# A change to a kernel

A Trainium2 kernel in raw Bass. Each change is traced through the code before it is run; then its result is given, and at the end why.

## The inputs

From the reference program:

~~~python
D_MODEL = 1024
BATCH = 1
SEQ = 256
DEPTH = 2
A_HEADS = 4
A_HEAD_DIM = 128
D_A = A_HEADS * A_HEAD_DIM
CHUNK = 128
B_GROUPS = 4
D_B = D_MODEL - D_A
B_CONV = 3
D_IN_AB = 2 * D_A + 3 * D_B
D_RNN = D_MODEL
LRU_HEADS = 8
LRU_HEAD_DIM = D_RNN // LRU_HEADS
C_CONV = 4
LRU_C = 8.0
N_GROUPS = 4
EXPERTS_PER_GROUP = 8
N_EXPERTS = N_GROUPS * EXPERTS_PER_GROUP
TOP_K = 2
D_EXPERT = 512
MOE_BLOCK = 128
N_EVEN = (DEPTH + 1) // 2
N_ODD = DEPTH // 2
EPS = 1e-6
POOL_WINDOWS = (2, 4, 8, 16)
POOL_GROUPS = len(POOL_WINDOWS)
POOL_GROUP_DIM = D_MODEL // 8
POOL_DIM = POOL_GROUPS * POOL_GROUP_DIM
POOL_WMAX = max(POOL_WINDOWS)
HEAD_DIM = 64
N_Q_HEADS = D_MODEL // 128
N_KV_HEADS = 2
GQA_GROUP = N_Q_HEADS // N_KV_HEADS
ATTN_DIM = N_Q_HEADS * HEAD_DIM
KV_DIM = N_KV_HEADS * HEAD_DIM
WINDOW = 128
BLOCK = 128
ROPE_THETA = 500000.0
ROT_DIM = HEAD_DIM // 4
N_BRANCHES = 2
IN_DIM = POOL_DIM + ATTN_DIM + 2 * KV_DIM + N_BRANCHES * D_MODEL
D_FF = 2816
def setup_inputs(seed=0):
    out = dict(first_inputs(seed))
    for name, value in second_inputs(seed + 1).items():
        if name != "x":
            out[name + "_2"] = value
    return out
def setup_inputs(seed=0):
    import zlib
    import numpy as np
    out = dict(_drawn_inputs(seed))
    spreads = {}
    factors = {'c_b_a': 8.0,
     'c_b_x': 5.849,
     'moe_b_rg': 4.089,
     'q_norm_2': 8.0,
     'k_norm_2': 8.0,
     'sinks_2': 46.118}
    for name, (base, spread) in spreads.items():
        noise = np.random.default_rng([zlib.crc32(name.encode()), seed]).standard_normal(out[name].shape)
        drawn = base * np.exp(spread * noise) if base else spread * noise
        out[name] = __import__('jax').numpy.asarray(drawn.astype(out[name].dtype))
    for name, factor in factors.items():
        out[name] = (out[name] * factor).astype(out[name].dtype)
    return out
~~~

## The kernel

This version passes the check below. Parts that the changes do not touch are left out, as marked.

~~~python
import numpy as np
import concourse.bass as bass
from concourse import mybir
from concourse.alu_op_type import AluOpType as ALU
F32 = mybir.dt.float32
I32 = mybir.dt.int32
BF16 = mybir.dt.bfloat16
F32R = mybir.dt.float32r
ACTF = mybir.ActivationFunctionType
X = mybir.AxisListType.X
P = 128
D = 1024
KD = D // P
T = 256
# ... lines 15 to 25 left out
D_FF = 2816
GF = 2
N_GRP = D_FF // P // GF
# ... lines 29 to 39 left out
EXP_F = KD * D_EXP
# ... lines 41 to 77 left out
def dense_chunks():
# ... lines 79 to 84 left out
    def rows(n, l, g):
        return lambda f: of_rows(f(n, l)[g * GF * P:(g + 1) * GF * P])
# ... lines 87 to 90 left out
    chunks = []
    chunks += [(("ab", j), wide("ab_w_in", 0, 2 * CHUNK, j), j > 0) for j in range(2)]
    chunks += [(("ab", 2 + j), cols("ab_w_in", 0, c * CHUNK), True) for j, c in enumerate((0, 1, 6, 7, 8, 9, 4, 5))]
    chunks += [(("ab", 10 + c), cols("ab_w_out", 0, c * CHUNK), True) for c in range(4)]
    chunks += [(("lru", c), cols("c_w_in", 0, (4 + c) * CHUNK), c > 0) for c in range(4)]
# ... lines 96 to 104 stand in the diff
                for kind, g in ffn_order:
                    piece = rows(w + "_down_2", l, g) if kind == "d" else cols(w + "_gu_2", l, g * CHUNK + (D_FF if kind == "u" else 0))
                    chunks.append(((s, kind, g), piece, (s, kind, g) != ("f10", "g", 0)))
                continue
            chunks += [((s, j), wide("w_in_2", l, 2 * CHUNK, j), True) for j in range(2)]
            chunks += [((s, 2 + j), cols("w_in_2", l, c * CHUNK), True) for j, c in enumerate([4, 0, 1] + list(range(5, 13)))]
# ... lines 111 to 119 left out
    def up(self, *event):
        self.n += self.step
        self.at[event] = self.n
        return self.sem
# ... lines 124 to 128 left out
    def wait_ge(self, signal, *event):
        value = signal.value(event)
        if self.seen.get(signal.name, 0) < value:
            self.seen[signal.name] = value
            self.e.wait_ge(signal.sem, value)
def build(nc, a, out, known):
    G, V, S, TE = nc.gpsimd, nc.vector, nc.scalar, nc.tensor
    PE, ACT, DVE, POOL, SP = (Waiting(e) for e in (nc.tensor, nc.scalar, nc.vector, nc.gpsimd, nc.sync))
    mm = nc.tensor.matmul
# ... lines 138 to 142 left out
    products = signal("products")
    rounded = signal("rounded")
    acted = signal("acted")
    remainder = signal("remainder")
    vec = signal("vec")
# ... lines 148 to 163 left out
    def place(name, n, dt=F32, at=None):
        if at is None:
            at = top[0]
            top[0] += (4 * n + 63) // 64 * 64
        return nc.alloc_sbuf_tensor_at(name, [P, n], dt, offset=at)[:, :], at
    def k_view(ap, n):
        return ap.rearrange("p (k n) -> p k n", n=n)
    consts, _ = place("consts", n_const)
    small, _ = place("small", n_small)
    xflat, _ = place("xT", KD * T)
    hflat, h_at = place("hT", KD * T)
    xT, hT = k_view(xflat, T), k_view(hflat, T)
    work, work_at = place("work", WORK_F)
    rinv, _ = place("rinv", T + 8)
    root_inverse, rinv, of_token = rinv, rinv[:, 0:T], rinv[:, T:T + TT]
    both = [place(n, KD)[0] for n in ("gain_both", "gain_squared")]
    most_tokens, _ = place("most_tokens", 2, I32)
    zeros, _ = place("zeros", 256, F32)
    zeros = nc.alloc_sbuf_tensor_at("zeros16", [P, 512], BF16, offset=_)[:, :]
    probe, _ = place("probe", 1)
    n_route = KD * (N_GROUPS + N_EXP)
    routers, _ = place("routers", 2 * n_route)
    w_route = [k_view(routers[:, l * n_route:(l + 1) * n_route], N_GROUPS + N_EXP) for l in range(2)]
    dense, dense_at = place("dense_ring", RING * RING_F)
    dense_ring = [dense[:, s * RING_F:(s + 1) * RING_F] for s in range(RING)]
    ring3, ring3_at = place("expert_ring_a", 3 * EXP_F)
    lent, lent_at = place("expert_ring_b", 3 * EXP_F)
    spare_place, spare_at = place("spare_place", EXP_F)
    assert top[0] <= nc.sbuf_top
    expert_ring = [m[:, s * EXP_F:(s + 1) * EXP_F] for m in (ring3, lent) for s in range(3)]
    extra = [dense[:, s * EXP_F:(s + 1) * EXP_F] for s in range(3)]
    further_places = [work[:, 0:EXP_F], spare_place]
    w_halves = [[place(f"w_{h}{i}", RING_F, F32R, where + 4 * j * RING_F)[0] for j, h in enumerate(("hi", "lo"))]
                for i, where in enumerate((lent_at, lent_at + 8 * RING_F, spare_at))]
# ... lines 198 to 205 stand in the diff
    again_done = {(l, tag): (nc.alloc_semaphore(f"pe_{tag}{l}"), nc.alloc_semaphore(f"act_{tag}{l}"),
                             nc.alloc_semaphore(f"dve_{tag}{l}"),
                             [nc.alloc_semaphore(f"matrix{s}_{tag}{l}") for s in range(RING)],
                             nc.alloc_semaphore(f"shift_{tag}{l}"))
                  for l in range(2) for tag in ("more", "rest")}
# ... lines 211 to 233 left out
    xs = k_view(wk(KD * P), P)
    y_slots = wk(D)
    silu_g, hid, hidT = ([wk(2 * P) for _ in range(2)] for _ in range(3))
# ... lines 237 to 239 left out
    lg = k_view(wk(TT * ROWS * PER_GROUP), ROWS * PER_GROUP)
    posm, gates, chosen = (k_view(wk(TT * N_EXP), N_EXP) for _ in range(3))
    one1 = k_view(wk(TT * ROWS * PER_GROUP), ROWS * PER_GROUP)
    rest_of, one2 = (k_view(m[:, 0:TT * ROWS * PER_GROUP], ROWS * PER_GROUP) for m in hid)
    gmx = k_view(wk(TT * 8), 8)
    col_of = [gmx[:, :, i:i + 1] for i in range(8)]
    row_max, row_max2, row_rank = (k_view(wk(TT * ROWS), ROWS) for _ in range(3))
# ... lines 247 to 253 left out
    square_sum, final_sum = work[:, NORM_F:NORM_F + 2 * T], work[:, NORM_F + 2 * T:NORM_F + 3 * T]
    root, mean_of = work[:, NORM_F + 3 * T:NORM_F + 4 * T + TT], final_sum
    rinv_squared = final_sum
    rinv_final = work[:, 4096:4096 + T]
    silu_f = [work[:, i * GF * T:(i + 1) * GF * T] for i in range(2)]
# ... lines 259 to 264 stand in the diff
    at[0] = 0
    heads = wk(2 * TT * U * HD, scratch)
    qk = of_tokens(heads)
    qkT = k_view(heads[:, TT * U * HD:], T)
    merged = heads[:, 0:KD * T].rearrange("p (k t) -> p k t", k=KD)
# ... lines 270 to 272 left out
    sig = k_view(wk(16 * T, scratch), T)
# ... lines 274 to 278 left out
    poolT = k_view(wk(4 * T), T)
    poolY, oT = ([k_view(m[:, j * 4 * T:(j + 1) * 4 * T], T) for j in range(2)]
                 for m in (place("poolY", 8 * T, F32R, ring3_at)[0], place("oT", 8 * T, F32R, h_at)[0]))
    v_tok = k_view(wk(TT * P), P)
# ... lines 283 to 285 left out
    y_halves = [k_view(place(f"y_{h}", KD * T, F32R, work_at + 4 * j * KD * T)[0], T) for j, h in enumerate(("hi", "lo"))]
# ... lines 287 to 292 left out
    place_of = {key: n % RING for n, key in enumerate(order)}
    halved = [key for key, _, split in chunks if split]
    early = [key for key in halved if key[0] in ("ab", "lru")]
    halves_of = {key: n % 2 for n, key in enumerate(early)} | {key: n % 3 for n, key in enumerate(halved[len(early):])}
    held_by, held_before = {}, {}
    for key in halved:
# ... lines 299 to 301 left out
    FIRST = {"ab": ("ab", 0), "lru": ("lru", 0), "f10": ("f10", "g", 0)}
# ... lines 303 to 307 left out
        return key[1] in ("d", "wp", "wa") or key[0] in AS_COLUMNS and key[1] in (0, 1)
# ... lines 309 to 321 left out
    before = dict(zip(STAGES, ["in"] + STAGES))
# ... lines 323 to 347 left out
        DVE.seen[vec.name] = vec.n
# ... lines 349 to 351 left out
    def pair(ap, q):
        return ap[:, 2 * q:2 * q + 2, :]
    whole_h = view(work, 0, KD)
    def two(b):
        return b.rearrange("p (f t) -> p f t", f=2)
# ... lines 357 to 359 left out
    def places(l):
# ... lines 361 to 371 left out
        last, after = {}, []
# ... lines 373 to 390 left out
    def pe_program(_):
        emptied = [()] * 8
        def claim(b, *by):
            if emptied[b]:
                PE.wait_ge(*emptied[b])
            emptied[b] = by
# ... lines 397 to 401 left out
        def triple(o, w, x, start, stop, **kw):
            mm(o, w[0], x[0], start=start, stop=False, **kw)
            mm(o, w[0], x[1], start=False, stop=False, **kw)
            return mm(o, w[1], x[0], start=False, stop=stop, **kw)
# ... lines 406 to 419 left out
        def tile_products(key, b, ready, x=h_halves, ks=range(KD), between=None):
            w = weights(key)
            for f in range(2):
                if f and between:
                    between()
                PE.wait_ge(remainder, key, f)
# ... lines 426 to 430 left out
        def split_products(key, b, s, between=None):
            w = weights(key)
            for f in range(2):
                if f and between:
                    between()
                PE.wait_ge(rounded, key, f)
                for k in range(KD):
                    PE.wait_ge(remainder, "h", s, k)
                    mm(bank[b + f], w[0][:, f, k, :], h_pairs[:, k, :], start=k == 0, stop=False)
                PE.wait_ge(remainder, key, f)
# ... lines 441 to 443 left out
        def token_products(key, b, s):
            w = weights(key)
            PE.wait_ge(remainder, key, 1)
            for tt in range(TT):
                for k in range(KD):
                    PE.wait_ge(remainder, "h", s, k)
# ... lines 450 to 453 left out
        def wide_products(key, b, s):
            w = [k_view(m, 2 * CHUNK) for m in w_halves[halves_of[key]]]
            for tt in range(TT):
                for k in range(KD // 2):
                    kd = key[1] * KD // 2 + k
                    PE.wait_ge(remainder, key, k // 2)
                    PE.wait_ge(remainder, "h", s, kd)
# ... lines 461 to 465 left out
        def project(s, first, ready, ks=range(KD), x=h_halves):
# ... lines 467 to 565 left out
        def whole_by_rows(key, b, ready, x):
            w = k_view(slot(key), CHUNK)
            PE.wait_ge(dense_loaded[place_of[key]], *key)
            for k in range(KD):
                PE.wait_ge(*ready(k))
                for f in range(2):
                    ins = mm(bank[b][:, f * T:(f + 1) * T], w[:, k, f * P:(f + 1) * P], x[:, k, :], start=k == f == 0, stop=False,
                             skip_group_check=True)
# ... lines 574 to 596 left out
        def moe(l):
# ... lines 598 to 613 left out
            mm(b7[:, 2 * N_EXP:3 * N_EXP], C("ones"), chosen[:, 1, :], start=False, stop=True).then_inc(
# ... lines 615 to 629 left out
        def gate_up(pr, m, matrix, ks=range(KD)):
# ... lines 631 to 659 left out
        def quad(l, qd):
# ... lines 661 to 670 left out
            for pr in range(2):
                claim(2 + pr, vec, "hid", l, qd, pr)
                for m in range(2):
# ... lines 674 to 681 left out
                    if 2 * qd + pr + m == 0:
                        gate_up(pr, m, matrix, range(KD // 2)).then_inc(products.up("gu", l, 0, 0, "half"), 1)
                        gate_up(pr, m, matrix, range(KD // 2, KD)).then_inc(products.up("gu", l, 0, 0), 1)
                        continue
                    gate_up(pr, m, matrix).then_inc(products.up("gu", l, 2 * qd + pr, m), 1)
                PE.wait_ge(vec, "hid", l, qd, pr)
                claim(4, vec, "hidT", l, qd, pr)
                transposes(4, hid[pr]).then_inc(products.up("hidT", l, qd, pr), 1)
# ... lines 690 to 701 left out
                down_pair(pr, matrix).then_inc(products.up("down", l, 2 * qd + pr), 1)
# ... lines 703 to 708 left out
        def last_up(l, pr):
# ... lines 710 to 714 left out
            ins.then_inc(products.up("gu", l, LAST_PAIR, 1), 1)
        def last_down(l, pr):
# ... lines 717 to 721 left out
            ins.then_inc(products.up("down", l, LAST_PAIR), 1)
# ... lines 723 to 728 left out
        def further(l, tag, passes):
            fp, fa, fv, fm, _ = again_done[l, tag]
            with TE.Fori(0, passes) as p:
                with TE.Fori(0, QUADS) as g:
# ... lines 733 to 739 left out
                    for pr in range(2):
# ... lines 741 to 745 left out
                        transposes(4, hid[pr]).then_inc(fp, 1)
# ... lines 747 to 750 left out
                    for q, b in enumerate((5, 0, 1, 4)):
# ... lines 752 to 754 left out
        def ffn(s):
            def gate_up_of(g):
                mean_in = ("g", 1) if s == "f10" else None
                for kind, b in GLU_BANK.items():
                    key = (s, kind[0], g)
                    for f in range(2):
                        claim(b + f, *((acted, "part") if key in AS_LOADED else (vec, "joined")), s, kind, g)
                    if key in AS_LOADED:
                        first_products(s, b)
                    else:
                        split_products(key, b, s, (lambda: square_mean(s, 7)) if key[1:] == mean_in else None)
# ... lines 766 to 795 stand in the diff
                b = 1 + j if j < 3 else 6 + j % 2
                if j < 2:
                    if j == 0:
                        claim(1, acted, "qkv", s, 0)
                        claim(2, acted, "qkv", s, 1)
# ... lines 801 to 803 left out
                elif j == 2:
                    claim(b, acted, "qkv", s, j)
                    token_products((s, j), b, s)
                else:
                    claim(b, vec, *(("u", s, j) if j < 5 else ("scaled", s, j)))
                    tile_products((s, j), b, h_of(s))
                if j == 7:
                    PE.wait_ge(vec, "rope", s)
                    for tt in range(TT):
                        for j0, j1 in ((0, 4), (4, 5)):
                            bq = 1 + 2 * tt + j0 // 4
                            claim(bq, acted, "qkT", s, tt, j0)
# ... lines 816 to 819 left out
                if j == 8:
                    PE.wait_ge(acted, "qkT", s, 1, 4)
                    for b in range(6):
                        claim(b, vec, "score", s, *((1, b) if b < 4 else (0, b - 4)))
                    for i in range(4):
                        for g in range(2):
                            r = slice(g * HD, (g + 1) * HD)
                            mm(bank[2 * g + i // 2][:, (i % 2) * 2 * P:(i % 2 + 1) * 2 * P], qkT[r, i, P:2 * P], qkT[r, 4, :],
                               start=True, stop=True)
                            ins = mm(bank[4 + g][:, i * P:(i + 1) * P], qkT[r, i, 0:P], qkT[r, 4, 0:P],
                                     start=True, stop=True)
                    ins.then_inc(products.up("scores", s), 1)
                if j == 10:
                    PE.wait_ge(dense_loaded[place_of[s, "pool_w"]], s, "pool_w")
                    wp = k_view(slot((s, "pool_w"))[:, 0:4 * P], P)
                    PE.wait_ge(pooled, "pool", s)
                    for b in range(2):
                        claim(b, remainder, "poolY", s, 2 * b + 1)
                    for g in range(4):
                        ins = mm(bank[g // 2][:, (g % 2) * T:(g % 2 + 1) * T], wp[:, g, :], poolT[:, g, :], start=True, stop=True)
                    ins.then_inc(products.up("poolY", s), 1)
            PE.wait_ge(remainder, "poolY", s, 3)
# ... lines 842 to 857 left out
            claim(4, remainder, "oT", s, 0)
            claim(5, remainder, "oT", s, 1)
            for j in range(4):
                for g in range(2):
# ... lines 862 to 864 left out
                    mm(o[:, 0:P], v[0], pT_of(0, h, 0), start=True, stop=True)
                    mm(o[:, P:2 * P], v[0], pT_of(1, h, 0), start=True, stop=False)
                    ins = mm(o[:, P:2 * P], v[1], pT_of(1, h, 1), start=False, stop=True)
# ... lines 868 to 870 left out
            PE.wait_ge(remainder, "oT", s, 1)
            for i in range(4):
                branch(s, 1, i)
            project(s, 13, lambda k: (remainder, "merged", s, k // 2), x=y_halves)
        def branch(s, br, i):
            name, x = (("wp", poolY), ("wa", oT))[br]
            c, q = divmod(i, 2)
            key = (s, name, c)
            PE.wait_ge(remainder, key, 1)
            w = [k_view(m, 512) for m in w_halves[halves_of[key]]]
            b = BRANCH_BANK[br][i]
            claim(b, vec, "merge", s, br, i)
            for f in range(2):
                for k in range(4):
                    ins = triple(bank[b][:, f * T:(f + 1) * T], [v[:, k, (2 * q + f) * P:(2 * q + f + 1) * P] for v in w],
# ... lines 886 to 891 left out
                lru()
        for l in range(2):
            ffn(f"f1{l}")
            mix(l)
            ffn(f"f2{l}")
# ... lines 897 to 903 stand in the diff
        return key, f
    def act_program(_):
        probes = [0]
        def table(function):
# ... lines 908 to 911 left out
        def hi(key, halves=(0, 1)):
            ACT.wait_ge(dense_loaded[place_of[key]], *key)
            for f in halves:
                if held_before[key]:
                    ACT.wait_ge(products, *used(held_before[key], f))
                if key[0] in ("lru", "f10"):
                    where = ("b", halves_of[key]) if halves_of[key] < 2 else ("w", 1)
                    ACT.wait_ge(products, *last_of(0 if key[0] == "lru" else 1, *where))
                S.copy(half_of(key, f, 0), tile_of(slot(key), key, f)).then_inc(rounded.up(key, f), 1)
        def square_for_tokens(s, q):
# ... lines 922 to 924 left out
            S.activation(pair(squares_of_moe, q), pair(xT, q), ACTF.Square).then_inc(acted.up("sq", s, q), 1)
        def gained(s, q):
# ... lines 927 to 929 left out
            elif s == "f10":
                ACT.wait_ge(products, *last_of(1, "b", 2))
                ACT.wait_ge(vec, "gain_both")
            elif halves_free[s]:
                ACT.wait_ge(products, *halves_free[s])
            for k in (2 * q, 2 * q + 1):
                S.activation(h_halves[0][:, k, :], xT[:, k, :], ACTF.Copy, scale=GAIN[s][:, k:k + 1]).then_inc(
                    rounded.up("h", s, k), 1)
        def whole(s, ks=range(KD)):
            for k in ks:
                ACT.wait_ge(*x_event(s, k // 2))
                if s == "f10":
                    ACT.wait_ge(vec, "gain_both")
                S.activation(whole_h[:, k, :], xT[:, k, :], ACTF.Copy, scale=GAIN[s][:, k:k + 1]).then_inc(
                    acted.up("whole", s, k), 1)
        def squares(s):
            if s in hT_free:
                ACT.wait_ge(*hT_free[s])
            elif s != "ab":
                ACT.wait_ge(products, "ms", before[s])
            for q in range(4):
                S.activation(pair(hT, q), pair(xT, q), ACTF.Square).then_inc(acted.up("sq", s, q), 1)
# ... lines 952 to 955 left out
        def ab():
# ... lines 957 to 972 left out
            for j in range(2):
                hi(("ab", 4 + j))
                ACT.wait_ge(vec, "us", j)
                S.activation(pair(ab_y, j), pair(ab_y, j), ACTF.Gelu_apprx_tanh).then_inc(acted.up("u", j), 1)
            ACT.wait_ge(products, "wsT")
            S.copy(wsT.rearrange("p h t -> p (h t)"), bank[2]).then_inc(acted.up("wsT"), 1)
# ... lines 979 to 989 left out
            for q in range(4):
                ACT.wait_ge(products, ("ab", 9), 1)
                ACT.wait_ge(vec, *(("yb", q - 2) if q > 1 else ("ya", 2 * q + 1)))
                S.copy(pair(h_halves[0], q), pair(ab_y, q)).then_inc(rounded.up("y", q), 1)
# ... lines 994 to 1005 left out
        def lru():
# ... lines 1007 to 1053 left out
            for g in range(4):
                ACT.wait_ge(vec, "factor", g)
                S.activation(pair(hT, g), pair(hT, g), ACTF.Sqrt).then_inc(acted.up("root", g), 1)
            for j in range(4):
                ACT.wait_ge(vec, "scaled_gate", j)
                S.activation(pair(lru_gate, j), pair(lru_gate, j), ACTF.Gelu_apprx_tanh).then_inc(acted.up("gelu", j), 1)
            for g in range(4):
                ACT.wait_ge(vec, "gy", g)
                ACT.wait_ge(products, ("lru", 7), 1)
                S.copy(pair(h_halves[0], g), pair(lru_gate, g)).then_inc(rounded.up("gy", g), 1)
# ... lines 1064 to 1093 left out
        def quad(l, qd):
            ACT.wait_ge(products, "gather", l, qd, 0)
            if qd:
                ACT.wait_ge(products, "gu", l, 2 * qd - 1, 1)
            S.copy(xs[:, 0:4, :].rearrange("p k c -> p (k c)"), bank[0]).then_inc(acted.up("xs", l, qd), 1)
# ... lines 1099 to 1101 left out
            S.copy(spread, bank[5][:, 0:T]).then_inc(acted.up("spread", l, qd), 1)
            for pr in range(2):
                ACT.wait_ge(products, "gu", l, 2 * qd + pr, 1)
                if qd:
                    ACT.wait_ge(vec, "hid", l, qd - 1, pr)
                silu_of(pr).then_inc(acted.up("silu", l, qd, pr), 1)
            ACT.wait_ge(products, "down", l, 2 * qd + 1)
            S.copy(y_slots[:, 0:512], bank[6]).then_inc(acted.up("y", l, qd), 1)
# ... lines 1110 to 1115 left out
        def further(l, tag, passes):
            fp, fa, fv, _, _ = again_done[l, tag]
            with S.Fori(0, passes) as p:
                with S.Fori(0, QUADS) as g:
                    it = p * QUADS + g
                    S.wait_ge(fp, it * 10 + 1)
                    S.copy(xs[:, 0:4, :].rearrange("p k c -> p (k c)"), bank[0]).then_inc(fa, 1)
                    S.wait_ge(fp, it * 10 + 3)
                    S.copy(spread, bank[5][:, 0:T]).then_inc(fa, 1)
# ... lines 1125 to 1128 left out
                    S.copy(y_slots[:, 0:512], bank[6]).then_inc(fa, 1)
                    S.wait_ge(fv, it * 14 + 14)
        def ffn(s):
            if s == "f10":
                whole(s)
            hi((s, "u", 0))
            if s == "f10":
# ... lines 1136 to 1138 left out
            def part(kind, n):
                b = GLU_BANK[kind]
                ACT.wait_ge(products, (s, kind[0], n), 1)
                if (s, kind, n) == ("f10", "gate", 0):
                    ins = S.copy(silu_f[0], bank[b])
                else:
                    if n > (s == "f10" and kind == "gate"):
                        ACT.wait_ge(vec, "joined", s, kind, n - 1)
                    ins = S.copy(two(part_f[kind]), ps[:, b:b + 2, T:2 * T])
                ins.then_inc(acted.up("part", s, kind, n), 1)
            def silu(n):
                ACT.wait_ge(vec, "gate", s, n)
# ... lines 1151 to 1159 stand in the diff
            hi((s, "u", 1))
            part("up", 0)
# ... lines 1162 to 1180 stand in the diff
                for q in range(4):
                    gained(after, q)
                squares(after)
        def rms_final():
            ACT.wait_ge(vec, "mean_of")
# ... lines 1186 to 1208 left out
        def mix(l):
            s = f"m{l}"
            hi((s, 1))
            coming = [(s, j) for j in range(2, 13)] + [(s, "wp", 0), (s, "wp", 1)]
            for j in range(13):
                if j == 10:
                    for b in range(2):
# ... lines 1216 to 1219 left out
                        ins.then_inc(rounded.up("poolY", s, b), 1)
                if j not in (10, 11):
                    hi(coming[j])
# ... lines 1223 to 1251 left out
            for b in (0, 2, 4):
                ACT.wait_ge(products, "pT", s, b)
                S.copy(pT[:, 4 * b * P:4 * (b + 1) * P], bank[PT_BANK[b]]).then_inc(acted.up("pT", s, b), 1)
            hi((s, "wa", 0))
            for q in range(2):
                ACT.wait_ge(products, "oT", s)
                S.copy(oT[0][:, 2 * q:2 * q + 2, :], two(bank[4 + q])).then_inc(rounded.up("oT", s, q), 1)
            hi((s, "wa", 1))
            hi((s, 13))
            for q in range(4):
# ... lines 1262 to 1264 left out
                S.copy(pair(y_halves[0], q), pair(merged, q)).then_inc(rounded.up("merged", s, q), 1)
# ... lines 1266 to 1275 left out
    def dve_program(_):
        def lo(key, halves=(0, 1)):
            for f in halves:
                DVE.wait_ge(rounded, key, f)
                V.tensor_tensor(half_of(key, f, 1), tile_of(slot(key), key, f), half_of(key, f, 0).bitcast(F32),
                                ALU.subtract).then_inc(remainder.up(key, f), 1)
        def lo_pair(event, halves, src, q):
            DVE.wait_ge(rounded, *event)
            V.tensor_tensor(pair(halves[1], q), pair(src, q), pair(halves[0], q).bitcast(F32),
                            ALU.subtract).then_inc(remainder.up(*event), 1)
        def less(s, q):
            for k in (2 * q, 2 * q + 1):
                DVE.wait_ge(rounded, "h", s, k)
                DVE.wait_ge(*x_event(s, q))
                V.scalar_tensor_tensor(h_halves[1][:, k, :], xT[:, k, :], GAIN[s][:, k:k + 1], h_halves[0][:, k, :].bitcast(F32),
                                       ALU.mult, ALU.subtract).then_inc(remainder.up("h", s, k), 1)
# ... lines 1292 to 1304 left out
        def add_to_x(s, q, b, scale):
            if s == "f10":
                DVE.wait_ge(vec, "x_final", 2 * q + 1)
            xs_ = xflat[:, q * 2 * T:(q + 1) * 2 * T]
            V.scalar_tensor_tensor(xs_, bank[b], scale, xs_, ALU.mult, ALU.add).then_inc(vec.up("x", s, q), 1)
        def project(s, first, ahead, scale):
            for j in range(4):
# ... lines 1312 to 1317 left out
                else:
                    for k in (2 * j, 2 * j + 1):
                        DVE.wait_ge(vec, "x", s, j)
                        V.tensor_scalar(hT[:, k, :], xT[:, k, :], GAIN[after_of(s)][:, k:k + 1], None, ALU.mult).then_inc(
# ... lines 1322 to 1329 left out
        def ab():
# ... lines 1331 to 1344 left out
            for j, b in enumerate((3, 4)):
                DVE.wait_ge(products, ("ab", 2 + j), 1)
                V.tensor_tensor(pair(ab_y, j), two(bank[b]), over_tiles(rinv), ALU.mult).then_inc(vec.up("us", j), 1)
# ... lines 1348 to 1375 left out
            V.tensor_tensor(pair(ab_y, 2), two(bank[3]), pair(ab_acc, 0), ALU.mult).then_inc(vec.up("yb", 0), 1)
# ... lines 1377 to 1388 left out
            V.tensor_tensor(pair(ab_y, 3), two(bank[4]), pair(ab_acc, 1), ALU.mult).then_inc(vec.up("yb", 1), 1)
# ... lines 1390 to 1417 left out
        def lru():
# ... lines 1419 to 1439 left out
            def factors(g):
                DVE.wait_ge(acted, "tanh", g, 1)
                DVE.wait_ge(vec, "xr", 2 * g + 1)
                V.scalar_tensor_tensor(pair(lru_bx, g), pair(lru_bx, g), 1.0, pair(lru_xr, g), ALU.add, ALU.mult).then_inc(
                    vec.up("input", g), 1)
            def more_factors(g):
                DVE.wait_ge(acted, "ra", g)
                DVE.wait_ge(vec, "input", g)
                V.tensor_tensor(pair(lru_xr, g), pair(lru_ra, g), pair(lru_ra, g), ALU.mult).then_inc(
                    vec.up("ra_squared", g), 1)
                DVE.wait_ge(vec, "ra_squared", g)
                V.scalar_tensor_tensor(pair(hT, g), pair(lru_xr, g), 1.0, pair(hT, g), ALU.add, ALU.mult).then_inc(
                    vec.up("factor", g), 1)
            def gated(g):
                DVE.wait_ge(acted, "gelu", g)
                DVE.wait_ge(vec, "scan", 2 * g + 1)
                V.tensor_tensor(pair(lru_gate, g), pair(lru_gate, g), pair(lru_xr, g), ALU.mult).then_inc(vec.up("gy", g), 1)
            def scaled_gate(j):
                DVE.wait_ge(products, ("lru", 4 + j), 1)
                V.tensor_tensor(pair(lru_gate, j), two(bank[4 + j]), over_tiles(rinv), ALU.mult).then_inc(
# ... lines 1460 to 1582 left out
        def quad(l, qd):
# ... lines 1584 to 1597 left out
            if qd:
                DVE.wait_ge(products, "gu", l, 2 * qd - 1, 1)
            V.tensor_copy(xs[:, 4:8, :].rearrange("p k c -> p (k c)"), bank[1]).then_inc(vec.up("xs", l, qd), 1)
            for pr in range(2):
# ... lines 1602 to 1604 left out
                hid_of(pr).then_inc(vec.up("hid", l, qd, pr), 1)
                DVE.wait_ge(products, "hidT", l, qd, pr)
                if qd:
                    DVE.wait_ge(products, "down", l, 2 * (qd - 1) + pr)
                V.tensor_copy(hidT[pr], bank[4][:, 0:2 * P]).then_inc(vec.up("hidT", l, qd, pr), 1)
            DVE.wait_ge(products, "down", l, 2 * qd + 1)
# ... lines 1611 to 1657 left out
        def final_squares():
            DVE.wait_ge(vec, "gain_squared")
            for k in range(KD):
                DVE.wait_ge(acted, "sq", "f10", k // 2)
# ... lines 1662 to 1667 left out
        def mean_final():
            DVE.wait_ge(products, "ms", "f10")
            seq(V.tensor_scalar(rinv_final, bank[7][:, 0:T], EPS, EPS * EPS, ALU.mult, ALU.add))
            seq(V.tensor_tensor(mean_of, rinv_final, bank[7][:, T:2 * T], ALU.add), "mean_of")
        def scale_final():
            DVE.wait_ge(acted, "rms_final")
            seq(V.reciprocal(rinv, mean_of), "rinv", "f10")
        def x_final():
            DVE.wait_ge(acted, "rms", "f10")
            seq(V.reciprocal(rinv_final, root[:, 0:T]))
            for k in range(KD):
                V.scalar_tensor_tensor(xT[:, k, :], xT[:, k, :], FINAL[:, k:k + 1], rinv_final, ALU.mult, ALU.mult).then_inc(
                    vec.up("x_final", k), 1)
        def ffn(s):
            if s == "f10":
# ... lines 1683 to 1688 left out
            def joined(kind, n):
                b, to = GLU_BANK[kind], (silu_f if kind == "gate" else hid_f)[n % 2]
                if n >= 2:
                    DVE.wait_ge(vec, "hid", s, n - 2)
                    DVE.wait_ge(rounded, "hid", s, n - 2)
                    DVE.wait_ge(remainder, "hid", s, n - 2)
                DVE.wait_ge(acted, "part", s, kind, n)
                V.tensor_tensor(two(to), ps[:, b:b + 2, 0:T], two(part_f[kind]), ALU.add).then_inc(vec.up("joined", s, kind, n), 1)
            def scaled(kind, n):
                to = (silu_f if kind == "gate" else hid_f)[n % 2]
                DVE.wait_ge(*((acted, "part") if (s, kind, n) == ("f10", "gate", 0) else (vec, "joined")), s, kind, n)
                V.tensor_tensor(two(to), two(to), over_tiles(rinv), ALU.mult).then_inc(vec.up(kind, s, n), 1)
            def hidden(n):
                DVE.wait_ge(acted, "silu", s, n)
# ... lines 1703 to 1713 stand in the diff
            if s == "f10":
                final_squares()
                joined("up", 0)
                mean_final()
                lo((s, "u", 1), (0,))
# ... lines 1719 to 1721 left out
            else:
                joined("gate", 0)
                lo((s, "u", 1))
                joined("up", 0)
                reciprocal_later(s)
# ... lines 1727 to 1753 stand in the diff
                less(after, 3)
        def head_norm(s):
            l = int(s[1])
            qf, sf = qk.rearrange("p a u c -> p (a u) c"), sq.rearrange("p a u c -> p (a u) c")
            mf = ms.rearrange("p a u -> p (a u)")
# ... lines 1759 to 1772 left out
            for tt in range(TT):
                c, sn = (C(n)[:, tt * HALF_ROT:(tt + 1) * HALF_ROT].unsqueeze(1).to_broadcast([P, U, HALF_ROT])
                         for n in ("cos", "sin"))
                for i, (x, f) in enumerate(((x1, c), (x2, sn), (x2, c), (x1, sn))):
                    ins = V.tensor_tensor(rt[i][:, tt], x[:, tt], f, ALU.mult)
            seq(ins)
            for tt in range(TT):
                V.tensor_tensor(x1[:, tt], rt[0][:, tt], rt[1][:, tt], ALU.subtract)
# ... lines 1781 to 1818 left out
        def mix(l):
            s = f"m{l}"
            lo((s, 1))
            coming = [(s, j) for j in range(2, 13)] + [(s, "wp", 0), (s, "wp", 1)]
            heads_parts, past, own = head_norm(s), softmax(s, 1), softmax(s, 0)
            for j in range(13):
# ... lines 1825 to 1832 left out
                elif 3 <= j < 5:
# ... lines 1834 to 1836 left out
                    V.tensor_tensor(uT[:, 2 * (j - 3):2 * (j - 3) + 2, EDGE:], two(bank[b]), over_tiles(rinv), ALU.mult).then_inc(
                        vec.up("u", s, j), 1)
                elif j >= 5:
                    b, c = 6 + j % 2, 2 * (j - 5)
                    DVE.wait_ge(products, (s, j), 1)
                    V.tensor_tensor(sig[:, c:c + 2, :], two(bank[b]), over_tiles(rinv), ALU.mult).then_inc(
# ... lines 1843 to 1853 left out
                elif j == 10:
                    next(own)
                    for g in range(4):
                        DVE.wait_ge(rounded, "poolY", s, g // 2)
                        V.scalar_tensor_tensor(poolY[1][:, g, :], bank[g // 2][:, (g % 2) * T:(g % 2 + 1) * T],
                                               small_of("pool_scale_2", l * 4 + g, 1), poolY[0][:, g, :].bitcast(F32),
                                               ALU.mult, ALU.subtract).then_inc(remainder.up("poolY", s, g), 1)
# ... lines 1861 to 1869 left out
            for q in range(2):
                DVE.wait_ge(rounded, "oT", s, q)
                V.tensor_tensor(oT[1][:, 2 * q:2 * q + 2, :], two(bank[4 + q]), oT[0][:, 2 * q:2 * q + 2, :].bitcast(F32),
                                ALU.subtract).then_inc(remainder.up("oT", s, q), 1)
# ... lines 1874 to 1921 left out
    def sp_program(_):
# ... lines 1923 to 1931 left out
        def dense_load(n):
            key = order[n]
            if n >= RING:
                old = order[n - RING]
                if old in splits:
                    SP.wait_ge(remainder, old, 1)
# ... lines 1938 to 1959 left out
        def experts(l, first, last):
            for n in range(first, last):
                old = PLACES[l][1][n]
                if old == 0:
                    for i in range(2):
                        SP.wait_ge(products, "gu", l, 0, 0, *(() if i else ("half",)))
# ... lines 1966 to 2028 left out
        for l in range(2):
            last = order.index(("ab", 13) if l == 0 else ("lru", 11)) + 1
# ... lines 2031 to 2038 left out
            for i, both in enumerate(EXTRA[l]):
                for d in both:
                    old = [k for k in order[:last] if place_of[k] == d][-1]
                    SP.wait_ge(products if old in AS_LOADED else remainder, old, 1)
                experts(l, n, n + 1)
                n += 1
                if i == 0:
                    if l == 0:
                        SP.wait_ge(remainder, "y", 3)
                    else:
                        SP.wait_ge(remainder, "gy", 3)
# ... lines 2050 to 2117 left out
~~~

## The check

Each version is built for the chip and then run in the instruction-level simulator with its race detector on. The run must end, and the outputs must be finite and agree with the reference within bounds. A version can fail by a data race, a semaphore race, a deadlock, NaN or inf, wrong values, a read of memory that it has not written, or a refusal by the build. The simulator fills memory that was never written with NaN and refuses most reads of bytes that still belong to an earlier tile. The race detector takes semaphore waits and drains, with what follows from them, as order. Queue order serves between TensorE's matmuls and transposes, except in the row-tile case below; on another engine it does not order a compute instruction's write after an earlier compute instruction's read, whatever the distance. It also counts as data races, when nothing orders them, two engines on one PSUM bank and 32-partition quadrant, reads included; two matmuls from different row tiles of one tiling mode into one bank and quadrant; and two Pool instructions in which different Q7 cores both read or both write the same 16 partitions, the cores being counted from each operand's start partition. A wait on an engine's compute instruction covers its earlier compute instructions. Most reads of SBUF or PSUM bytes last written under another tensor's name are refused, padding included.

## Change 1, to the kernel above

~~~diff
--- before.py
+++ after.py
@@ -96,9 +96,7 @@
     chunks += [(("lru", n), heads_of(n, 0), False) for n in ("c_w_a", "c_w_x")]
     chunks += [(("lru", 4 + c), cols("c_w_in", 0, c * CHUNK), True) for c in range(4)]
     chunks += [(("lru", 8 + c), cols("c_w_out", 0, c * CHUNK), c >= 2) for c in range(4)]
-    ffn_order = [("g", 0), ("u", 0), ("g", 1), ("u", 1)]
-    for n in range(N_GRP):
-        ffn_order += [("d", n)] + ([("g", n + 2), ("u", n + 2)] if n + 2 < N_GRP else [])
+    ffn_order = [(kind, n) for n in range(N_GRP) for kind in "gu"] + [("d", n) for n in range(N_GRP)]
     for l in range(2):
         for s, w in ((f"f1{l}", "w_ffn1"), (f"m{l}", None), (f"f2{l}", "w_ffn2")):
             if w:
@@ -198,8 +196,7 @@
     h_both, _ = place("h_both", 2 * KD * T, F32R, lent_at + 16 * RING_F)
     h_pairs = k_view(h_both, 2 * T)
     h_halves = [h_pairs[:, :, j * T:(j + 1) * T] for j in range(2)]
-    hid_halves = [[place(f"hid_{h}{i}", GF * T, F32R, ring3_at + 4 * (2 * i + j) * GF * T)[0]
-                   for j, h in enumerate(("hi", "lo"))] for i in range(2)]
+    hid_pairs = k_view(place("hid_pairs", N_GRP * GF * 2 * T, F32R, ring3_at)[0], 2 * T)
     scratch, _ = place("scratch", SCRATCH_F, F32, ring3_at + 16 * GF * T)
     ps = nc.alloc_psum_tensor("ps", [P, 8, 512], F32)
     bank = [ps[:, b, :] for b in range(8)]
@@ -259,6 +256,13 @@
     hid_f = [work[:, (2 + i) * GF * T:(3 + i) * GF * T] for i in range(2)]
     part_f = {kind: work[:, (4 + i) * GF * T:(5 + i) * GF * T] for i, kind in enumerate(("gate", "up"))}
     GLU_BANK = {"gate": 0, "up": 2}
+    PAIR_BANK = ((0, 1), (2, 3), (4, 5), (6, 7))
+    def sums_of(q, j):
+        b0, b1 = PAIR_BANK[q]
+        return ps[:, b0:b1 + 1, j * T:(j + 1) * T]
+    def coming(s, i):
+        n, kind = divmod(i, 2)
+        return (s, "gu"[kind], n) if n < N_GRP else (s, "d", i - 2 * N_GRP)
     U, L = N_HEADS, T + EDGE
     def of_tokens(m):
         return m[:, 0:TT * U * HD].rearrange("p (a u c) -> p a u c", a=TT, u=U)
@@ -766,30 +770,45 @@
                 if g == 0 and not mean_in:
                     square_mean(s, 7)
             def down(g):
-                key, x = (s, "d", g), hid_halves[g % 2]
+                key = (s, "d", g)
                 w = weights(key)
+                def joint(f, ks):
+                    PE.wait_ge(rounded, key, f)
+                    for k in ks:
+                        mm(bank[PAIR_BANK[k // 2][k % 2]], w[0][:, f, k, :], hid_pairs[:, g * GF + f, :], start=g == f == 0,
+                           stop=False, skip_group_check=True)
+                    PE.wait_ge(remainder, key, f)
+                    for k in ks:
+                        ins = mm(bank[PAIR_BANK[k // 2][k % 2]][:, 0:T], w[1][:, f, k, :], hid_pairs[:, g * GF + f, 0:T],
+                                 start=False, stop=False, skip_group_check=True)
+                    return ins
                 PE.wait_ge(remainder, "hid", s, g)
-                last = g == N_GRP - 1
-                steps = [(f, k) for f in range(GF) for k in range(KD)]
-                if last:
-                    steps = [(f, k) for q in range(4) for f in range(GF) for k in (2 * q, 2 * q + 1)]
+                if g == 0:
+                    for ks in (range(4, 8), range(0, 4)):
+                        for k in ks:
+                            claim(PAIR_BANK[k // 2][k % 2], vec, "x", s, k // 2)
+                        for f in range(GF):
+                            ins = joint(f, ks)
+                            if ks[0] == 0:
+                                ins.then_inc(products.up(key, f), 1)
+                elif g < N_GRP - 2:
+                    for f in range(GF):
+                        joint(f, range(KD)).then_inc(products.up(key, f), 1)
+                else:
                     PE.wait_ge(remainder, key, 1)
-                for n, (f, k) in enumerate(steps):
-                    PE.wait_ge(remainder, key, f)
-                    ins = triple(bank[4 + k // 2][:, (k % 2) * T:(k % 2 + 1) * T], [v[:, f, k, :] for v in w],
-                                 [h[:, f * T:(f + 1) * T] for h in x], g == f == k % 2 == 0, False, skip_group_check=True)
-                    if last and n % 4 == 3:
-                        ins.then_inc(products.up(key, "q", n // 4), 1)
-                    elif not last and k == KD - 1:
-                        ins.then_inc(products.up(key, f), 1)
-            gate_up_of(0)
-            for g in range(1, N_GRP):
+                    for q in range(4):
+                        if q // 2 == N_GRP - 1 - g:
+                            PE.wait_ge(vec, "x_part", s, q)
+                        for f in range(GF):
+                            for j, k in enumerate((2 * q, 2 * q + 1)):
+                                ins = triple(bank[PAIR_BANK[q][j]][:, 0:T], [v[:, f, k, :] for v in w],
+                                             [hid_pairs[:, g * GF + f, h * T:(h + 1) * T] for h in range(2)], False, False,
+                                             skip_group_check=True)
+                        ins.then_inc(products.up(key, "q", q), 1)
+            for g in range(N_GRP):
                 gate_up_of(g)
-                if g == 1:
-                    for q in range(4):
-                        claim(4 + q, vec, "x", s, q)
-                down(g - 1)
-            down(N_GRP - 1)
+            for g in range(N_GRP):
+                down(g)
         def mix(l):
             s = f"m{l}"
             for j in range(13):
@@ -897,7 +916,7 @@
     def used(key, f):
         if by_rows(key) and key[1] in (0, 1) or key[0][0] == "m" and key[1] == 2:
             return key, 1
-        if key[1] == "d" and key[2] == N_GRP - 1:
+        if key[1] == "d" and key[2] >= N_GRP - 2:
             return key, "q", 3
         if key[1] in ("wp", "wa"):
             return "branch", key[0], int(key[1] == "wa"), 2 * key[2] + 1
@@ -1151,9 +1170,7 @@
                 S.activation(silu_f[n % 2], silu_f[n % 2], ACTF.Silu).then_inc(acted.up("silu", s, n), 1)
             def hid_hi(n):
                 ACT.wait_ge(vec, "hid", s, n)
-                if n >= 2:
-                    ACT.wait_ge(products, (s, "d", n - 2), 1)
-                S.copy(hid_halves[n % 2][0], hid_f[n % 2]).then_inc(rounded.up("hid", s, n), 1)
+                S.copy(hid_pairs[:, n * GF:(n + 1) * GF, 0:T], two(hid_f[n % 2])).then_inc(rounded.up("hid", s, n), 1)
             last = N_GRP - 1
             hi((s, "g", 1))
             part("gate", 0)
@@ -1162,19 +1179,18 @@
             if s == "f10":
                 rms_final()
             rms_later(s, 7)
-            hi((s, "d", 0))
+            hi((s, "g", 2))
             silu(0)
             hid_hi(0)
             for n in range(1, N_GRP):
-                if n > 1:
-                    hi((s, "d", n - 1))
                 part("gate", n)
-                hi((s, "d", n) if n == last else (s, "g", n + 1))
+                hi(coming(s, 2 * n + 3))
                 silu(n)
                 part("up", n)
-                if n < last:
-                    hi((s, "u", n + 1))
+                hi(coming(s, 2 * n + 4))
                 hid_hi(n)
+            for g in range(3, N_GRP):
+                hi((s, "d", g))
             if s != "f21":
                 after = STAGES[STAGES.index(s) + 1]
                 hi((after, 0) if after[0] == "m" else (after, "g", 0))
@@ -1703,11 +1719,11 @@
                 DVE.wait_ge(vec, "up", s, n)
                 V.tensor_tensor(hid_f[n % 2], silu_f[n % 2], hid_f[n % 2], ALU.mult).then_inc(vec.up("hid", s, n), 1)
                 if n == 0:
-                    lo((s, "d", 0), (0,))
+                    lo((s, "g", 2), (0,))
                 DVE.wait_ge(rounded, "hid", s, n)
                 DVE.wait_ge(vec, "hid", s, n)
-                V.tensor_tensor(hid_halves[n % 2][1], hid_f[n % 2], hid_halves[n % 2][0].bitcast(F32),
-                                ALU.subtract).then_inc(remainder.up("hid", s, n), 1)
+                of_n = hid_pairs[:, n * GF:(n + 1) * GF]
+                V.tensor_tensor(of_n[:, :, T:2 * T], two(hid_f[n % 2]), of_n[:, :, 0:T].bitcast(F32), ALU.subtract).then_inc(remainder.up("hid", s, n), 1)
             last = N_GRP - 1
             sum_squares(s)
             lo((s, "g", 1))
@@ -1727,27 +1743,33 @@
                 scaled("gate", 0)
             scaled("up", 0)
             hidden(0)
-            lo((s, "d", 0), (1,))
+            lo((s, "g", 2), (1,))
             for n in range(1, N_GRP):
-                if n > 1:
-                    lo((s, "d", n - 1))
                 joined("gate", n)
                 scaled("gate", n)
-                lo((s, "d", n) if n == last else (s, "g", n + 1))
+                lo(coming(s, 2 * n + 3))
                 joined("up", n)
                 scaled("up", n)
-                if n < last:
-                    lo((s, "u", n + 1))
+                lo(coming(s, 2 * n + 4))
                 hidden(n)
                 if s == "f10" and n == 1:
                     x_final()
+            for g in range(3, N_GRP):
+                lo((s, "d", g))
             key = (s, "d", last)
+            for q in (2, 3, 0, 1):
+                DVE.wait_ge(products, *(((s, "d", last - 2), 1) if q >= 2 else ((s, "d", last - 1), "q", 1)))
+                if s == "f10":
+                    DVE.wait_ge(vec, "x_final", 2 * q + 1)
+                V.scalar_tensor_tensor(pair(xT, q), sums_of(q, 1), 0.5, pair(xT, q), ALU.mult, ALU.add).then_inc(
+                    vec.up("x_part", s, q), 1)
             if s != "f21":
                 after = STAGES[STAGES.index(s) + 1]
                 lo((after, 0) if after[0] == "m" else (after, "g", 0))
             for q in range(4):
                 DVE.wait_ge(products, key, "q", q)
-                add_to_x(s, q, 4 + q, 0.5)
+                DVE.wait_ge(vec, "x_part", s, q)
+                V.scalar_tensor_tensor(pair(xT, q), sums_of(q, 0), 0.5, pair(xT, q), ALU.mult, ALU.add).then_inc(vec.up("x", s, q), 1)
                 if s != "f21" and q:
                     less(after, q - 1)
             if s != "f21":
~~~

### Trace

1. The diff, hunk by hunk.
- `ffn_order`: all 22 gate/up chunks, then 11 "d" chunks (N_GRP = 2816/128/2 = 11); this moves `place_of`, `halves_of`, `held_before`.
- `hid_halves` becomes `hid_pairs`, F32R, 22 tiles of 2*T, at `ring3_at`.
- New `PAIR_BANK`, `sums_of`, `coming`.
- PE `down`: all eight banks, `joint` for g ≤ 8, `triple` for g = 9, 10, waits on `x_part`; the downs run after all gate/ups.
- `used`: "d" 9 now also maps to `("q", 3)`.
- ACT `hid_hi`: writes `hid_pairs`, loses its wait on `products` of "d" n-2; new `hi` order.
- DVE: matching `lo` order, new `x_part` adds from bank columns T:2T, final adds from 0:T.

2. Does `hid_pairs` fit? 11*2*512 = 11264 words = 45056 bytes. `ring3` is 3*EXP_F = 3*8*512 words = 49152 bytes with the expert width 512; the kernel's `D_EXP` line is left out. It fits. It overlaps `scratch` (from byte 8192 of the ring) and `poolY` (first 8192 bytes), whose printed users are in `mix`. `hid_hi(0)` waits `vec "hid"`, which follows gate products, which wait `remainder "h" s`, downstream of the previous stage's x. The next `mix` hangs on `"x", s, q`, which waits the last down products. Each slot is written under the name `hid_pairs` by ACT (0:T) and DVE (T:2T) before `down` reads it, and `remainder "hid" s g` covers both since DVE waits `rounded "hid"`. The dropped ACT wait guarded reuse of two buffers; within a stage no slot is reused now.

3. Does the weight sequence match? Positions: g_n = 2n, u_n = 2n+1, d_g = 22+g. ACT: u0, g1, u1, g2, then n=1 gives `coming` 5 = u2, 6 = g3; n=9 gives 21 = u10, 22 = d0; n=10 gives d1, d2; the loop adds d3..d10. DVE follows the same order. With three halves in turn, position p waits on the products of p-3. `hi(5)` needs u1's... position 2 = g1, already waited by `part("gate", 1)`; `hi(6)` needs position 3 = u1, waited by `part("up", 1)`. `hi(d0)` needs u9, `hi(d1)` g10, `hi(d2)` u10. `hi(d3)` needs `(d0, f)`, which needs `remainder "hid" 0..`, all issued earlier. No cycle in the ring of halves.

4. The next stage's first keys: `hi((after, 0))` holds the halves of d8, event `(d8, f)`, which exists; the following two map to d9 and d10 `("q", 3)`, both raised. `halves_free` and `hT_free` are left out.

5. Is there a cycle at the tail? DVE runs `lo(d10)` before `x_part`; it needs `hi(d10)`, which needs `(d7, f)`; PE reaches that without `x_part`. `x_part` 2, 3 wait `(d8, 1)`. PE at g=9: `q // 2 == 1`, so q = 0, 1 run free and raise `(d9,"q",1)`, then q = 2, 3 wait `x_part`. `x_part` 0, 1 wait `(d9,"q",1)`; PE at g=10 waits them at q = 0, 1. The chain resolves.

6. PSUM conflicts at the tail. DVE reads banks 4-7 while PE writes 0-3 (g=9, q = 0, 1), then reads 0-3 while PE writes 4-7. At g=10 PE writes pair q after `x_part` q and DVE reads it after `(d10,"q",q)`. During `x_part` 2 and 3, PE enters banks 4, 5 only after `x_part` 2. The final read of banks 4-7 follows `(d10,"q",2/3)`. Each pair has one engine at a time.

7. Claims at g=0. Banks 0-3 were last claimed with `(vec, "joined", s, kind, 10)`; `joined` waits `acted "part"`, so ACT's read of T:2T is covered. Bank 7 is claimed inside `square_mean`, which is left out; its readers (`mean_final`, the rms path) precede `remainder "hid" s 0`. All eight banks are then claimed with `(vec,"x",s,q)`, so the next stage's claims wait properly. In `mix`, `claim(1, ...)` and `claim(2, ...)` at j == 0 claim banks 1 and 2; lines 801 to 803 are left out.

8. Accumulation. At g=0, f=0 each bank gets `start=True` over all 512 columns, one full bank, every bit set again by the write. Later matmuls add. Columns T:2T hold w_hi·hid_lo for g ≤ 8; at g = 9, 10 `triple` puts all three terms in 0:T. `x_part` 0, 1 read T:2T after g=9 wrote only 0:T, so nothing is lost. `sums_of(q, j)` is [P, 2, T], bank 2q+j ↔ k = 2q+j, matching `pair(xT, q)`. The sum is 0.5*(part + main), as before. One PSUM input per DVE instruction.

9. In `down(0)`, `products (d0, f)` is raised only in the second `ks` pass; matmuls complete in program order per the Trainium skill, "TensorE: Matmul & The Clock Gate", so it covers the first pass.

10. The `x_part` write to `xT` is new and earlier than the old add. Who read `xT` before? DVE's `less(s, q)` raises `remainder "h"`, PE waits each k in `split_products`, and `x_part` waits later products: ordered. ACT's `gained` is covered by `less` waiting `rounded "h"`. ACT's `squares(s)` reads `xT` and raises `acted "sq"`; `sum_squares` and `square_mean` are left out, but later ACT instructions (`part`, `silu`) are waited by DVE and a wait covers earlier ones. For f10, `x_final` is waited explicitly. The previous stage's write is covered through `x_event`. The final add waits `x_part` q.

11. ACT `hid_hi(n)` reads `hid_f[n % 2]`; `joined` for n+2 still waits `rounded` and `remainder "hid"`. The F32R write by `S.copy` and the DVE subtract keep their dtypes; the operands become 3-D views with steps inside the row, 2*T apart, and start at partition 0. The moving operand `hid_pairs[:, i, :]` has 512 columns, the same form as `h_pairs[:, k, :]`, within the one-bank limit.

12. For f10, is `ring3` free of the last expert reads when ACT writes `hid_pairs` past byte 8192, now all three slots? `hid_hi` follows products of f10 gate/up on PE, which stand after the MoE matmuls in PE order. The expert DMAs into those slots were waited by those matmuls; unused prefetches cannot be seen, the SP lines are left out. `dense_load` waits `remainder old 1`, built from `order`; with RING unseen, loads run ahead of `hi` in the same order as before, two keys ahead at most of PE.

13. No fault follows from the printed lines. The riskiest new access is DVE's `x_part` read of banks mid-accumulation, closed by `PE.wait_ge(vec, "x_part", s, q)` and the waits on `(d8, 1)` and `(d9,"q",1)`. The residual risk lies in left-out lines (`halves_free`, `hT_free`, bank claims in `mix`, ring reuse), most likely as a race. The version is expected to pass.

Verdict before the run: it passes the check (chance of passing: 77 in 100).

### Result

The version passed the check.

## Why change 1 passed

A near version failed with a data race:

~~~text
PsumBankConflict: PSUM bank conflict (core 0): DVE READ(ps) and the earlier PE WRITE(ps) both use PSUM bank 1, partitions 0-31, and nothing orders them: the earlier instruction is PE instruction #5314 and engine DVE is only synchronized with PE instructions through #5305.
Prior Instruction I-7133 :  PE Matmult out=[dt.float32@ps_set+512:[[4096, 128], [1, 256]]] in=[dt.float32r@hid_pairs_73_set+10752:[[11264, 128], [1, 256]], dt.float32r@w_lo1_69_set+1024:[[2048, 128], [1, 128]]] start_tensor_calc=False stop_tensor_calc=False tile_size=(128, 128) tile_position=(0, 0) 
[cut]
~~~

From that version to this one:

~~~diff
--- before.py
+++ after.py
@@ -257,8 +257,8 @@
     part_f = {kind: work[:, (4 + i) * GF * T:(5 + i) * GF * T] for i, kind in enumerate(("gate", "up"))}
     GLU_BANK = {"gate": 0, "up": 2}
-    PAIR_BANK = ((1, 2), (0, 3), (4, 5), (6, 7))
+    PAIR_BANK = ((0, 1), (2, 3), (4, 5), (6, 7))
     def sums_of(q, j):
         b0, b1 = PAIR_BANK[q]
-        return ps[:, b0:b1 + 1:b1 - b0, j * T:(j + 1) * T]
+        return ps[:, b0:b1 + 1, j * T:(j + 1) * T]
     def coming(s, i):
         n, kind = divmod(i, 2)
@@ -792,5 +792,5 @@
                             if ks[0] == 0:
                                 ins.then_inc(products.up(key, f), 1)
-                elif g < N_GRP - 1:
+                elif g < N_GRP - 2:
                     for f in range(GF):
                         joint(f, range(KD)).then_inc(products.up(key, f), 1)
@@ -798,4 +798,6 @@
                     PE.wait_ge(remainder, key, 1)
                     for q in range(4):
+                        if q // 2 == N_GRP - 1 - g:
+                            PE.wait_ge(vec, "x_part", s, q)
                         for f in range(GF):
                             for j, k in enumerate((2 * q, 2 * q + 1)):
@@ -915,5 +917,5 @@
         if by_rows(key) and key[1] in (0, 1) or key[0][0] == "m" and key[1] == 2:
             return key, 1
-        if key[1] == "d" and key[2] == N_GRP - 1:
+        if key[1] == "d" and key[2] >= N_GRP - 2:
             return key, "q", 3
         if key[1] in ("wp", "wa"):
@@ -1756,6 +1758,6 @@
                 lo((s, "d", g))
             key = (s, "d", last)
-            for q in range(4):
-                DVE.wait_ge(products, (s, "d", last - 1), 1)
+            for q in (2, 3, 0, 1):
+                DVE.wait_ge(products, *(((s, "d", last - 2), 1) if q >= 2 else ((s, "d", last - 1), "q", 1)))
                 if s == "f10":
                     DVE.wait_ge(vec, "x_final", 2 * q + 1)
~~~

The weakest place is VectorE's `x_part` read of `sums_of(q, 1)` while TensorE is still accumulating the down projection. The rule comes from the check and from the Trainium skill, "PSUM — Partial Sum Buffer": two engines on one bank and quadrant collide even on disjoint columns.

In the near version the read waited for TensorE only through `(s, "d", last - 1), 1`, and TensorE went on into group 10 with no wait for the read. The message's matmul reads `hid_pairs` at 10752 = 21 × 512, so g = 10, f = 1, and `w_lo1` at 1024; it writes bank 1, columns 0:T, which the near version's `PAIR_BANK[0]` = (1, 2) gives to k = 0. That is the ninth matmul of group 10, and #5314 − #5305 = 9. The message is cut before it prints the VectorE read, but the code fixes it as `x_part` for q = 0: bank 1 belongs to pair 0, and the final read of that pair waits for `key, "q", 0`, which covers this matmul.

This version takes turns. Pairs 2 and 3 are read after `(s, "d", last - 2), 1`, while group 9, now on the `triple` path through `elif g < N_GRP - 2`, writes banks 0–3. Pairs 0 and 1 are read after `(s, "d", last - 1), "q", 1`. The line `PE.wait_ge(vec, "x_part", s, q)` under `q // 2 == N_GRP - 1 - g` keeps TensorE out of each pair until its read ends: q = 2, 3 at g = 9, q = 0, 1 at g = 10. On a chip: not run.

The trace in hindsight. One sentence of step 12 is false: the loads do not keep their former order, since `ffn_order` changed, and `dense_load` waits on the key RING places back, so the bound of two keys ahead of TensorE holds for `hi` with its three halves, not for the loads. Steps 5 and 6 decided it: they ran the tail for g = 9 and 10 and closed the `x_part` reads with the same waits whose absence failed the near version. The message's row of 11264 confirms step 2's size of `hid_pairs`.

Several steps rested on left-out lines: step 2 on `D_EXP`, step 4 on `halves_free` and `hT_free`, step 7 on a guessed claim of bank 7 inside `square_mean`, step 10 on `sum_squares`, and step 12 on the SP lines and RING. The pass settles these doubts for the simulator only.

To carry over. When a change lets VectorE read part of a PSUM bank in the middle of an accumulation, check both directions: the read waits for the last earlier matmul into that bank, and the next matmul into it waits for the read. Disjoint columns of one bank and quadrant do not keep the engines apart.
